# A change to a kernel

A Trainium2 kernel in raw Bass. Each change is traced through the code before it is run; then its result is given, and at the end why.

## The inputs

From the reference program:

~~~python
D_MODEL = 1024
BATCH = 1
SEQ = 256
DEPTH = 2
GRID_W = 64
CTX_LEN = 256
CHUNK = 64
SHORT_CONV = 3
GLA_HEADS = 4
GLA_DK = 128
GLA_DV = 256
GLA_GATE_RANK = 16
GLA_GATE_TAU = 16.0
SSD_HEADS = 16
SSD_HEADDIM = 64
SSD_STATE = 128
SSD_GROUPS = 2
DT_MIN = 0.001
DT_MAX = 0.1
CONF_CH = D_MODEL
CONF_KERNEL = 31
GDN_HEADS = 8
GDN_DK = 128
GDN_DV = 128
N_EXPERTS = 16
EC_CAPACITY = 2
EXPERT_FF = D_MODEL
GLA_QK = GLA_HEADS * GLA_DK
GLA_V = GLA_HEADS * GLA_DV
SSD_INNER = SSD_HEADS * SSD_HEADDIM
SSD_BC = SSD_GROUPS * SSD_STATE
GDN_QK = GDN_HEADS * GDN_DK
GDN_V = GDN_HEADS * GDN_DV
AB_SPLITS = (GLA_QK, GLA_QK, GLA_V, GLA_V, 2 * GLA_GATE_RANK, SSD_INNER, SSD_INNER, SSD_BC, SSD_BC, 2 * SSD_HEADS)
IN_AB = 2 * GLA_QK + 2 * GLA_V + 2 * GLA_GATE_RANK + 2 * SSD_INNER + 2 * SSD_BC + 2 * SSD_HEADS
AB_MIX = GLA_V + SSD_INNER
CD_SPLITS = (CONF_CH, CONF_CH, GDN_QK, GDN_QK, GDN_V, GDN_V, 2 * GDN_HEADS, 2 * GDN_HEADS)
CD_MIX = CONF_CH + GDN_V
~~~

The reference program's inputs, by name, type and shape:

~~~text
x: float32 [1, 256, 1024]
c: float32 [1, 1024]
ctx: float32 [1, 256, 1024]
c_ctx: float32 [1024]
mod_w: float32 [2, 1024, 6144]
mod_b: float32 [2, 6144]
norm1_g: float32 [2, 1024]
norm2_g: float32 [2, 1024]
ab_w_in: float32 [1, 1024, 5696]
ab_b_in: float32 [1, 5696]
ab_w_out: float32 [1, 2048, 1024]
ab_b_out: float32 [1, 1024]
gla_w_gate2: float32 [1, 2, 16, 512]
gla_b_gate2: float32 [1, 2, 512]
gla_norm_g: float32 [1, 1024]
ssd_conv_w: float32 [1, 3, 1536]
ssd_conv_b: float32 [1, 1536]
ssd_dt_bias: float32 [1, 2, 16]
ssd_a_log: float32 [1, 2, 16]
ssd_d: float32 [1, 16]
ssd_norm_g: float32 [1, 1024]
cd_w_in: float32 [1, 1024, 6176]
cd_b_in: float32 [1, 6176]
cd_w_out: float32 [1, 2048, 1024]
cd_b_out: float32 [1, 1024]
conf_dw_w: float32 [1, 31, 1024]
conf_dw_b: float32 [1, 1024]
conf_ln_g: float32 [1, 1024]
conf_ln_b: float32 [1, 1024]
gdn_conv_w: float32 [1, 3, 3072]
gdn_a_log: float32 [1, 2, 8]
gdn_dt_bias: float32 [1, 2, 8]
gdn_norm_g: float32 [1, 1024]
moe_router: float32 [2, 1024, 16]
moe_w1: float32 [2, 16, 1024, 1024]
moe_w3: float32 [2, 16, 1024, 1024]
moe_w2: float32 [2, 16, 1024, 1024]
final_norm_g: float32 [1024]
~~~

## The kernel

This version passes the check below. Parts that the changes do not touch are left out, as marked.

~~~python
from contextlib import ExitStack
import concourse.bass as bass
from concourse import mybir
ALU = mybir.AluOpType
ACT = mybir.ActivationFunctionType
F32 = mybir.dt.float32
I32 = mybir.dt.int32
BF16 = mybir.dt.bfloat16
AX = mybir.AxisListType
P = 128
D = 1024
KD = D // P
SEQ = 256
T = 2 * SEQ
NT = T // P
CH = 64
NC = T // CH
GH, GDV = 4, 256
SH = 16
CK = 31
GW, ROWS = 64, SEQ // 64
PADW = GW + CK - 1
E, CAP = 16, 32
Q = E // 4
TINY = 1e-30
COLS = [("mod_b0", 48), ("mod_b1", 48), ("norm1", 16), ("norm2", 16), ("final", 8), ("cvec", 16),
        ("ab_b", 45), ("ab_bout", 8), ("gla_bg", 8), ("gla_g", 8), ("ssd_cw", 36), ("ssd_cb", 12),
        ("ssd_g", 8), ("ssd_dtb", 1), ("ssd_alog", 1), ("cd_b", 49), ("cd_bout", 8), ("conf_w", 248),
        ("conf_b", 8), ("conf_g", 8), ("conf_bb", 8), ("gdn_cw", 72), ("gdn_g", 8), ("gdn_dtb", 1),
        ("gdn_alog", 1)]
COL_AT = {}
NCOLS = 0
for _name, _width in COLS:
    COL_AT[_name] = NCOLS
    NCOLS += _width
AB_GLA = [("small", 0)] + [("q", i) for i in range(4)] + [("k", i) for i in range(4)] \
    + [("v", i) for i in range(8)] + [("r", i) for i in range(8)]
AB_SSD = [("xs", i) for i in range(8)] + [("bm", 0), ("bm", 1), ("cm", 0), ("cm", 1)] + [("z", i) for i in range(8)]
CD_ALL = [("small", 0), ("gb", 0), ("ga", 0)]
for _i in range(8):
# ... lines 41 to 46 stand in the diff
    g = mod(0, 0)
    g += [("gla", 8 * i, 1) for i in range(4)]
    g += mod(0, 1)
    g += [("ssd", 8 * i, 1) for i in range(3)]
# ... lines 51 to 63 stand in the diff
             ("w3", 1, 0), ("w3", 1, 1), ("w2", 0, 0), ("w2", 1, 0), ("w2", 0, 1), ("w2", 1, 1)]
class Ring:
    def __init__(self):
        self.groups = weight_groups()
        self.first, self.at, self.landed = {}, {}, []
        total = [0] * RING
        for n, (stage, i, dmas) in enumerate(self.groups):
            self.at[stage, i] = n
            self.first.setdefault(stage, n)
            total[n % RING] += 16 * dmas
            self.landed.append(total[n % RING])
def hybrid_backbone(nc, A, out):
    rg = Ring()
    with ExitStack() as ctx:
        def sem(name):
            return ctx.enter_context(nc.semaphore(name))
        def sb(name, shape, dt=F32, stack=ctx):
            return stack.enter_context(nc.sbuf_tensor(name, shape, dt))
        bank01 = ctx.enter_context(nc.psum_tensor("bank01", [P, 2, 512], F32))
        bank23 = ctx.enter_context(nc.psum_tensor("bank23", [P, 2, 512], F32))
        ps = [bank01[:, 0, :], bank01[:, 1, :], bank23[:, 0, :], bank23[:, 1, :]] \
            + [ctx.enter_context(nc.psum_tensor(f"bank{i}", [P, 512], F32))[:, :] for i in range(4, 8)]
        ring = sb("ring", [P, RING, 4, 2048])
        x = sb("x", [P, KD, T])
        hT = sb("hT", [P, KD, T])
        cols = sb("cols", [P, NCOLS])
        modT = sb("modT", [P, 2, 12, 4, 2])
        afac = sb("afac", [P, 2, 2, KD, 2])
        ident = sb("ident", [P, P])
        ones = sb("ones", [P, P])
        m_far = sb("m_far", [P, 2, P], BF16)
        identb = sb("identb", [P, P], BF16)
        rst64 = sb("rst64", [P, T])
        rst128 = sb("rst128", [P, T])
        small = sb("small", [P, T])
        rstd = sb("rstd", [P, T])
        iota1 = sb("iota1", [P, CAP])
        gbias = sb("gbias", [P, KD, 2])
        act_c = sb("act_c", [P, KD, 32])
        mrow = sb("mrow", [P, 512])
        dsk = sb("dsk", [P, SH])
        def col(name, i=0, n=1):
            return cols[:, COL_AT[name] + i:COL_AT[name] + i + n]
        def mod(layer, part, k, s):
            return modT[:, layer, 2 * part + k // 4, k % 4, s:s + 1]
        with ExitStack() as st:
            mixA = sb("mixA", [P, 8, T], F32, st)
            with ExitStack() as s2:
                g_q = sb("g_q", [P, GH, T], F32, s2)
                g_k = sb("g_k", [P, GH, T], F32, s2)
                g_v = sb("g_v", [P, 8, NT, P], F32, s2)
                gcum = sb("gcum", [P, 8, T], F32, s2)
                ex = rstd
                e1 = sb("e1", [P, T], F32, s2)
                e3 = sb("e3", [P, T], F32, s2)
                qg = sb("qg", [P, T], F32, s2)
                attm = sb("attm", [P, 2, NT, P], F32, s2)
                egl = sb("egl", [P, 3, NC], F32, s2)
                m_gla = sb("m_gla", [P, 2, P], I32, s2)
                kk = x[:, 0:2, :]
                kdt = x[:, 2, :].rearrange("p (t d) -> p t d", d=P)
                sS = x[:, 4:8, :].rearrange("p a (b e) -> p (a b) e", b=2)
                ssq = sb("ssq", [P, 2, GH, 2], F32, s2)
                qg3 = sb("qg3", [P, T], F32, s2)
                gjunk = [x[:, 3, 0:GDV], x[:, 3, GDV:T]]
                w2p = kk.rearrange("p a (b c) -> p (a b) c", c=P)
                QG, K0, K1 = [qg[:, :], e1[:, :], qg3[:, :]], [kk[:, 0, :], e3[:, :]], [kk[:, 1, :], ex[:, :]]
                gz, gm, gu, gl = qg[:, :], attm[:, 0, :, :].rearrange("p t i -> p (t i)"), attm[:, 1, :, :].rearrange("p t i -> p (t i)"), ex[:, :]
            with ExitStack() as s2:
                zmix = sb("zmix", [P, 8, T], F32, s2)
                xs_t = sb("xs_t", [P, 8, NT, P], F32, s2)
                bmc = sb("bmc", [P, 2, T], F32, s2)
                cmc = sb("cmc", [P, 2, T], F32, s2)
                bm_t = sb("bm_t", [P, 2, NT, P], F32, s2)
                cpad = x[:, 0:3, :].rearrange("p a b -> p (a b)")[:, 0:4 * (SEQ + 2)].rearrange("p (a b c) -> p a b c", a=2, b=2)
                cacc = x[:, 4:6, :]
                s_in = sb("s_in", [P, 3, T], F32, s2)
                row1 = sb("row1", [P, T], F32, s2)
                sqb = sb("sqb", [P, T], F32, s2)
                dtT, acT, dtw, cdec, eal, albuf, nacT = [sb(f"ssd_g{i}", [P, NT, 64], F32, s2) for i in range(7)]
# ... lines 144 to 152 left out
        with ExitStack() as st:
# ... lines 154 to 158 left out
            gateT = sb("gateT", [P, 2, Q, SEQ], F32, st)
# ... lines 160 to 170 left out
            xg = [[xgs[:, b, s, :, :] for s in range(2)] for b in range(2)]
            yex = [pgate[:, s, :, :].rearrange("p a b -> p (a b)") for s in range(2)]
            sil = [small[:, :], mrow[:, :]]
        with ExitStack() as st:
            gluR = sb("gluR", [P, KD, ROWS, PADW], F32, st)
            og = sb("og", [P, KD, SEQ], F32, st)
            k_t = sb("k_t", [P, KD, NT, P], F32, st)
            q_t = sb("q_t", [P, KD, 2, P], F32, st)
            v_t = sb("v_t", [P, KD, NT, P], F32, st)
            wk = sb("wk", [P, 5, T], F32, st)
            gts = sb("gts", [P, 7, NT, 2, 8], F32, st)
            alogx = sb("alogx", [P, 1], F32, st)
            rkq = sb("rkq", [P, KD, 6], F32, st)
            onr = sb("onr", [P, KD, 2], F32, st)
            fmask = sb("fmask", [P, 6, 64], I32, st)
            hmask = sb("hmask", [P, 6, 64], I32, st)
            pmask = sb("pmask", [P, 5, 64], F32, st)
            emask = sb("emask", [P, 2, P], F32, st)
            trim = sb("trim", [P, 2, 64], F32, st)
            id64 = sb("id64", [P, 64], F32, st)
            conf = x[:, :, 0:SEQ]
            wkf = wk[:, :, :].rearrange("p a b -> p (a b)")
            cpad2 = wkf[:, 0:4 * (SEQ + 2)].rearrange("p (a b c) -> p a b c", a=2, b=2)
            cacc2 = wk[:, 3:5, :]
            gsig = [rstd[:, 256 * i:256 * i + 256] for i in range(2)]
            gval = [rst64[:, 256 * i:256 * i + 256] for i in range(2)]
            gcb = small[:, :]
            albuf2 = gts[:, 0:4, :, :, :].rearrange("p i t d h -> p i (t d h)")
            gcT, sT, negc, ekd, egl2, skT, ngcT = [gts[:, i, :, :, :] for i in range(7)]
            g_z, g_sp, g_u, g_l = [v[:, i, :, :].rearrange("p t c -> p (t c)") for v in (k_t, v_t) for i in (6, 7)]
            g_w = q_t[:, 6:8, :, :].rearrange("p h t c -> p (h t c)")
            def spaces(flat, *shapes):
                got, at = [], 0
                for n, width in shapes:
                    got.append([flat[:, at + width * i:at + width * i + width] for i in range(n)])
                    at += n * width
                return got
            lent = ring[:, rg.first["moe1"] % RING, :, :].rearrange("p j n -> p (j n)")
            glf = gluR[:, :, :, :].rearrange("p a b c -> p (a b c)")
            hTf = hT[:, :, :].rearrange("p a b -> p (a b)")
            [Yt], Hb, Fb, [Rs], K1t, qcs, Sg, rhs, vnk, vnc = spaces(
                lent, (1, 1024), (3, 512), (2, 512), (1, 512), (3, 512), (3, 512), (2, 128), (2, 128), (2, 128), (2, 128))
            kcs, es1 = spaces(hTf, (3, 1024), (1, 1024))
            es0, aqk, [qc] = spaces(glf, (1, 1024), (3, 512), (1, 256))
            [v1t] = spaces(wkf, (2, 512))
            csq = [kcs[2][:, 256 * i:256 * i + 256] for i in range(4)] + [es0[0][:, 256 * i:256 * i + 256] for i in range(4)]
            ES = [e.rearrange("p (d t c) -> p d t c", d=2, t=NT) for e in (es0[0], es1[0])]
            Yt = Yt.rearrange("p (d t c) -> p d t c", d=2, t=NT)
            Hb, Fb = [[v.rearrange("p (v t c) -> p v t c", v=2, t=NT) for v in b] for b in (Hb, Fb)]
            Rs = Rs.rearrange("p (v t c) -> p v t c", v=2, t=NT)
            U4, P4 = [b[:, :, 0:256].rearrange("p v (t c) -> p v t c", c=64) for b in (bank01, bank23)]
        landed = [sem(f"landed{i}") for i in range(RING)]
        w_used = sem("w_used")
        first_tiles = sem("first_tiles")
        early_in = sem("early_in")
        spare_in = sem("spare_in")
        consts_in = sem("consts_in")
        consts_made = sem("consts_made")
        S = {}
        def sg(name):
            if name not in S:
                S[name] = sem(name)
            return S[name]
        block = ctx.enter_context(nc.Block())
        def prime(eng, name):
            for _ in range(2):
                eng.drain().then_inc(sg(name), 1)
        def slot(n):
            return ring[:, n % RING, :, :]
        def load_experts(sp, first, layer):
            last = 12 * Q - 1
            for gi in range(12 * Q):
                n = first + gi
                if gi == RING:
                    sp.wait_ge(sg("x_ready"), 2 * layer + 1)
                    if layer:
                        for b in range(2):
                            sp.dma_start(xgs[:, b, 0, :, :].rearrange("p k c -> p (k c)"),
                                         A["moe_w"][layer, gi, :, 1024 * b:1024 * b + 1024]).then_inc(spare_in, 16)
                        sp.dma_start(htok[:, 0:2, :].rearrange("p t n -> p (t n)"), A["moe_w"][layer, gi, :, 2048:4096]).then_inc(spare_in, 16)
# ... lines 251 to 260 stand in the diff
                layer, r = int(stage[3]), int(stage[4])
                sp.dma_start(ring[:, s, :, :].rearrange("p g n -> p (g n)"), A["mod_w"][layer, r, i]).then_inc(landed[s], 16)
            elif stage in ("gla", "ssd", "cd"):
                w = A["cd_w"] if stage == "cd" else A["ab_w"]
                base, count = {"gla": (0, 25), "ssd": (25, 20), "cd": (0, 49)}[stage]
                m = min(8, count - i)
                if stage == "gla" and i == 0:
                    sp.dma_start(ring[:, s, :, :].rearrange("p a (b n) -> p (a b) n", b=2)[:, 0:2, :],
                                 w[0:2].rearrange("c p n -> p c n")).then_inc(first_tiles, 16)
                    sp.dma_start(ring[:, s, :, :].rearrange("p a (b n) -> p (a b) n", b=2)[:, 2:8, :],
                                 w[2:8].rearrange("c p n -> p c n")).then_inc(landed[s], 16)
                    return
                sp.dma_start(ring[:, s, :, :].rearrange("p a (b n) -> p (a b) n", b=2)[:, 0:m, :],
                             w[base + i:base + i + m].rearrange("c p n -> p c n")).then_inc(landed[s], 16)
            elif stage in ("about", "cdout"):
                w = A["ab_wo"] if stage == "about" else A["cd_wo"]
                sp.dma_start(ring[:, s, :, :], w[i:i + 4].rearrange("c p n -> p c n")).then_inc(landed[s], 16)
        GLA_KINDS = {"small": ("plain", False, True), "q": ("plain", False, True), "k": ("plain", False, True),
                     "v": ("plain", True, True), "r": ("silu", False, True)}
        SSD_KINDS = {"z": ("silu", False, True), "xs": ("conv", True, True), "bm": ("conv", True, True),
                     "cm": ("conv", False, True)}
        CD_KINDS = {"small": ("plain", False, True), "gb": ("gate", False, False), "ga": ("glu", False, False),
                    "og": ("silu", False, False), "q": ("conv", True, False), "k": ("conv", True, True), "v": ("conv", True, True)}
        counts = {"tile": 0, "turn": 0, "conv": 0}
        def plan(stage, tiles, kinds, bias, bias0):
            made = []
            for j, (kind, i) in enumerate(tiles):
                how, turn, both = kinds[kind]
                made.append(dict(group=rg.at[stage, j - j % 8], place=j % 8, kind=kind, i=i, how=how,
                                 no=counts["tile"], last=j % 8 == 7 or j == len(tiles) - 1,
                                 turn=counts["turn"] if turn else None, conv=counts["conv"] if how == "conv" else None,
                                 c0=0 if both else SEQ, bias=col(bias, bias0 + j)))
                counts["tile"] += 1
                counts["turn"] += turn
                counts["conv"] += how == "conv"
            return made
        PLAN = {"gla": plan("gla", AB_GLA, GLA_KINDS, "ab_b", 0), "ssd": plan("ssd", AB_SSD, SSD_KINDS, "ab_b", len(AB_GLA)),
                "cd": plan("cd", CD_ALL, CD_KINDS, "cd_b", 0)}
        def conv_pad(p):
            return (cpad2 if p["group"] >= rg.first["cd"] else cpad)[:, p["conv"] % 2]
        def conv_sum(p):
            return (cacc2 if p["group"] >= rg.first["cd"] else cacc)[:, p["conv"] % 2, :]
        def turn_source(p):
            if p["kind"] == "bm":
                return bmc[:, p["i"], :]
            if p["how"] == "conv":
                return conv_sum(p)
            return e1[:, :] if p["turn"] % 2 == 0 else e3[:, :]
        counts_ssd = 1 + max(p["turn"] for p in PLAN["ssd"] if p["turn"] is not None)
        conv_turn = [p["turn"] for made in PLAN.values() for p in made if p["conv"] is not None]
        SSD_ITEMS = [(g, d, i) for g in range(2) for i in range(3) for d in range(2)]
        SSD_KV = {z: v for v, z in enumerate([-4, -2, 0, 2, 4, 6, 13, 15, 17, 19, 21, 23])}
        SSD_ACC = {z: v for v, z in enumerate([-2, 0, 2, 4, 6, 8, 16, 17, 19, 21, 23, 25])}
        SSD_EVAC = {9: [0], 10: [1], 12: [2], 16: [3], 26: [4], 27: [5], 28: [6], 32: [7]}
        def ssd_order(d, i):
            return (1, 0, 3, 2)[i] if d else i
        def gla_kv_at(c):
            return ps[2 + 2 * (c % 2) + c // 4][:, 256 * (c // 2 % 2):256 * (c // 2 % 2) + 256]
        def heads(ap):
            return ap.rearrange("p (c a b) -> p c a b", a=2, b=64)
        def edge(d):
            return P - 1 if d == 0 else 0
        def used(layer, q, gi):
            return rg.first[f"moe{layer}"] + 12 * q + gi + 1
        def norm_bank(i):
            return ps[7] if i % 2 or i == 0 else ps[0]
        def out_scaled_at(layer, c):
            return (k_t[:, c % 2, :, :].rearrange("p t c -> p (t c)") if layer else s_in[:, c % 2, :])
        def gathered(layer, streams, q, b):
            return 16 * layer + 2 * len(streams) * q + b
        @block.sync
        def _(sp):
            sp.dma_start(cols[:, :], A["cols"]).then_inc(consts_in, 16)
            sp.dma_start(x[:, :, :], A["xT"].rearrange("(k p) t -> p k t", p=P)).then_inc(consts_in, 16)
            for n, (stage, i, dmas) in enumerate(rg.groups):
                if stage in ("moe0", "moe1"):
                    if i == 0:
                        if stage == "moe1":
                            sp.wait_ge(sg("gdn_O"), KD)
                        load_experts(sp, n, int(stage[3]))
                    continue
                if n >= RING:
                    sp.wait_ge(w_used, n - RING + 1)
                load_group(sp, n, stage, i)
            for half in range(2):
                sp.wait_ge(sg("out_ready"), half + 1)
                sp.dma_start(out.rearrange("(k p) t -> p k t", p=P)[:, 4 * half:4 * half + 4, :],
                             hT[:, 4 * half:4 * half + 4, SEQ:T]).then_inc(sg("out_written"), 16)
            sp.wait_ge(sg("out_written"), 32)
        @block.tensor
        def _(pe):
            mm = nc.tensor.matmul
            def group_in(n):
                pe.wait_ge(landed[n % RING], rg.landed[n])
# ... lines 355 to 357 left out
            def modulation_rows(layer, r):
                first = rg.first[f"mod{layer}{r}"]
# ... lines 360 to 363 left out
                for kh in range(2):
# ... lines 365 to 373 left out
                    last.then_inc(w_used, 1)
# ... lines 375 to 419 left out
            def project(made, lag=2, gates=None, ready=None, between=None):
                for j in range(len(made) + lag):
                    if between is not None:
                        between(j)
                    if j < len(made):
# ... lines 425 to 427 left out
                        elif p["no"] == 2 or p["place"] == 0:
# ... lines 429 to 438 left out
                        if p["last"]:
                            pe.drain().then_inc(w_used, 1)
# ... lines 441 to 519 left out
            def ssd():
                tiles = [slice(t * P, (t + 1) * P) for t in range(NT)]
                def spreads(k, hp):
# ... lines 523 to 526 left out
                    for d in range(2):
# ... lines 528 to 530 left out
                        elif u == 2:
# ... lines 532 to 601 left out
            def gdn():
# ... lines 603 to 607 left out
                def level_r(p, l):
# ... lines 609 to 612 left out
                    for d in range(2):
                        for t in range(NT):
# ... lines 615 to 619 left out
                            else:
                                to, of = half[d], half[1 - d]
                                last = mm(U4[to, d, t, :], S[of, d, t, to], H[of, 1, t, :], start=True, stop=True,
                                          skip_group_check=True, tile_position=(64 - 64 * d, 64 * d))
                    last.then_inc(sg("gdn_R"), 1)
                def level_p(p, l):
# ... lines 626 to 630 left out
                    elif p > 0:
# ... lines 632 to 814 left out
            def out_projection_cd():
                first = rg.first["cdout"]
                def chunk(c, k0):
                    if c % 4 == 0 and k0 == 0:
                        group_in(first + c // 4)
                    w = slot(first + c // 4)[:, c % 4, :].rearrange("p (k c) -> p k c", k=16)
                    if k0 == 0 and c >= 4:
                        pe.wait_ge(sg("out_scaled"), 8 + c - 3)
                    for k in range(k0, k0 + 8):
# ... lines 824 to 826 left out
                    if k0 == 8:
                        last.then_inc(sg("out_done"), 1)
                        if c % 4 == 3:
                            pe.drain().then_inc(w_used, 1)
# ... lines 831 to 847 left out
            def out_projection_ab():
                first = rg.first["about"]
                def chunk(c, k0):
                    if c % 4 == 0 and k0 == 0:
                        group_in(first + c // 4)
                    w = slot(first + c // 4)[:, c % 4, :].rearrange("p (k c) -> p k c", k=16)
                    if k0 == 0:
# ... lines 855 to 857 left out
                    for k in range(k0, k0 + 8):
# ... lines 859 to 861 left out
                    if k0 == 8:
                        last.then_inc(sg("out_done"), 1)
                        if c % 4 == 3:
                            pe.drain().then_inc(w_used, 1)
# ... lines 866 to 868 left out
                mm(ps[4], ones[:, :], squared[3], start=False, stop=True).then_inc(sg("ssd_sums"), 1)
                for c in range(1, 4):
                    chunk(c, 0)
                for c in range(4):
                    chunk(c, 8)
                for c in range(4, 8):
                    chunk(c, 0)
                    chunk(c, 8)
                norm_sum(1, 7, T)
            def route(layer, streams):
                tiles = [t for t in range(NT) if t // 2 in streams]
                c0 = tiles[0] * P
                def turn_tokens(i, t):
                    for half in range(2):
                        m = 2 * i + half + 8 * layer
                        if i >= 1:
                            pe.wait_ge(sg("htok_copied"), m - 1)
                        for k in range(4):
                            last = nc.tensor.transpose(ps[1 + half][:, k * P:(k + 1) * P],
                                                       hT[:, 4 * half + k, t * P:(t + 1) * P], ident[:, :])
                        last.then_inc(sg("htok_turned"), 1)
                if layer:
                    keep_warm(16, 5)
                pe.wait_ge(sg("router_in"), 16 * (layer + 1))
                for k in range(KD):
                    pe.wait_ge(sg("h_ready"), 8 * (2 * layer + 1) + k + 1)
                    last = mm(ps[0][0:E, c0:T], router[:, k, :], hT[:, k, c0:T], start=(k == 0), stop=(k == KD - 1))
                last.then_inc(sg("logits"), 1)
                turn_tokens(0, tiles[0])
                pe.wait_ge(sg("logits_copied"), layer + 1)
                for t in tiles:
                    last = nc.tensor.transpose(ps[3][:, E * t:E * t + E], lgT[:, t * P:(t + 1) * P], ident[0:E, 0:E])
                last.then_inc(sg("logits_turned"), 1)
                if layer == 0:
                    modulation_turn(1, 0)
                for i, t in enumerate(tiles):
                    if i:
                        turn_tokens(i, t)
                keep_warm(6 if layer else 2, 5)
                pe.wait_ge(sg("affinities"), 2 * layer + 1)
                for tt in range(2):
                    last = nc.tensor.transpose(ps[3][0:48, tt * P:(tt + 1) * P], affc[:, tt, :], ident[:, :])
                last.then_inc(sg("aff_turned"), 1)
                keep_warm(26, 5)
                pe.wait_ge(sg("affinities"), 2 * layer + 2)
                for tt in range(2):
                    last = nc.tensor.transpose(ps[4][:, 48 * tt:48 * tt + 48], pickw[:, 1, tt * P:(tt + 1) * P], ident[0:48, 0:48])
                last.then_inc(sg("aff_turned"), 1)
            def experts(layer, streams):
                first = rg.first[f"moe{layer}"]
                def gather(q, b):
                    if q >= Q or b >= 2 * len(streams):
                        return
                    half, s = b // len(streams), streams[b % len(streams)]
                    no = gathered(layer, streams, q, b)
                    if b >= 2:
                        pe.wait_ge(sg("moe_xg"), no - 1)
                    elif q > 0:
                        pe.wait_ge(sg("moe_added"), 8 * (Q * layer + q - 1))
                    for k in range(4):
                        ch = (4 * half + k) * P
                        for tt in range(2):
                            last = mm(ps[(4, 7)[b % 2]][:, k * P:(k + 1) * P], htok[:, 2 * s + tt, ch:ch + P], pick[:, s, tt, P * q:P * q + P],
                                      start=(tt == 0), stop=(tt == 1), skip_group_check=True)
                    last.then_inc(sg("gathered"), 1)
                def piece(g, n, i):
                    if g == 12 * Q - 1 and i < 8:
                        return early[:, 512 * i:512 * i + 512]
                    if layer and g == RING and i < 4:
                        return xgs[:, i // 2, 0, 4 * (i % 2):4 * (i % 2) + 4, :].rearrange("p k c -> p (k c)")
                    if layer and g == RING and i < 8:
                        return htok[:, (i - 4) // 2, 512 * (i % 2):512 * (i % 2) + 512]
                    if layer and g == RING and i < 12:
                        return pick[:, 0, i - 8, :] if i < 10 else gateT[:, 0, 2 * (i - 10):2 * (i - 10) + 2, :].rearrange("p q c -> p (q c)")
                    return ring[:, n % RING, :, :].rearrange("p a (b n) -> p (a b) n", b=4)[:, i, :]
                def product(q, gi, kh, lhs, banks):
                    g = 12 * q + gi
                    n = first + g
                    if g == 12 * Q - 1:
                        pe.wait_ge(early_in, 16 * (layer + 1))
# ... lines 949 to 961 stand in the diff
                    for s in streams:
                        for b in range(4):
                            last = nc.tensor.transpose(ps[bank + s][:, b * P:(b + 1) * P],
                                                       hid[s][:, 512 * hf + b * P:512 * hf + b * P + P], ident[:, :])
                    last.then_inc(sg("moe_turned"), 1)
                def scatter(q, steps):
                    if q < 0:
                        return
                    done = Q * layer + q
                    if q == 0 and steps[0] == 0:
                        pe.wait_ge(sg("routed"), layer + 1)
                    for dt in steps:
                        if dt % 4 == 0:
                            pe.wait_ge(sg("moe_ycopied"), 2 * done + dt // 4 + 1)
                        if 8 * done + dt >= 2:
                            pe.wait_ge(sg("moe_added"), 8 * done + dt - 1)
                        for s in streams:
                            last = mm(ps[(4, 7)[dt % 2]][:, 256 * s:256 * s + 256], yex[s][:, dt * P:(dt + 1) * P],
                                      gateT[:, s, q, :], start=True, stop=True, skip_group_check=True)
                        last.then_inc(sg("moe_sum"), 1)
                def turn_gates(u):
                    if u >= 2 * len(streams):
                        return
                    s, half = streams[u // 2], u % 2
                    pe.wait_ge(sg("picks"), 2 * layer + 2)
                    if u >= 2:
                        pe.wait_ge(sg("gates_copied"), 4 * layer + u - 1)
                    for r in range(2):
                        for tt in range(2):
                            last = nc.tensor.transpose(ps[5 + half][:, 256 * r + P * tt:256 * r + P * tt + P],
                                                       pgate[:, s, tt, (2 * half + r) * P:(2 * half + r + 1) * P], ident[:, :])
                    last.then_inc(sg("gates_turned"), 1)
                ns = len(streams)
                keep_warm(6 if layer else 10, 5)
                pe.wait_ge(sg("picks"), 2 * layer + 1)
                pe.wait_ge(sg("htok_copied"), 8 * layer + 4 * ns)
                for b in range(ns):
                    gather(0, b)
                for q in range(Q):
                    n = 2 * (Q * layer + q)
                    pe.wait_ge(sg("moe_xg"), gathered(layer, streams, q, ns))
                    if n:
                        pe.wait_ge(sg("moe_tcopied"), n)
                    product(q, 0, 0, xg[q % 2], 0)
                    scatter(q - 1, (0, 1))
                    if q == 0:
                        for b in range(ns, 2 * ns):
                            gather(0, b)
                        turn_gates(0)
                        turn_gates(1)
                    pe.wait_ge(sg("moe_xg"), gathered(layer, streams, q + 1, 0))
                    product(q, 1, 1, xg[q % 2], 0)
                    scatter(q - 1, (2, 3))
                    if q == 0:
                        turn_gates(2)
                        turn_gates(3)
                    if n:
                        pe.wait_ge(sg("moe_ycopied"), n)
                    product(q, 2, 0, xg[q % 2], 2)
                    scatter(q - 1, (4, 5))
                    product(q, 3, 1, xg[q % 2], 2)
                    scatter(q - 1, (6, 7))
                    pe.wait_ge(sg("moe_silu"), n + 1)
                    product(q, 4, 0, xg[q % 2], 0)
                    product(q, 5, 1, xg[q % 2], 0)
                    if q == 0:
                        pe.wait_ge(sg("gates_copied"), 4 * layer + 2 * ns)
                    turn(q, 0, 5)
                    product(q, 6, 0, xg[q % 2], 2)
                    gather(q + 1, 0)
                    product(q, 7, 1, xg[q % 2], 2)
                    gather(q + 1, 1)
                    pe.wait_ge(sg("moe_tcopied"), n + 1)
                    product(q, 8, 0, hidT, 5)
                    gather(q + 1, 2)
                    turn(q, 1, 0)
                    product(q, 9, 0, hidT, 2)
                    gather(q + 1, 3)
                    pe.wait_ge(sg("moe_tcopied"), n + 2)
                    product(q, 10, 1, hidT, 5)
                    product(q, 11, 1, hidT, 2)
                for dt in range(KD):
                    scatter(Q - 1, (dt,))
# ... lines 1045 to 1075 left out
        def _(act):
# ... lines 1077 to 1133 left out
            def project(made, dest, conv_bias=None, gates=False, between=None):
                def finish_conv(p):
                    c = p["conv"]
                    act.wait_ge(sg("conv_done"), c + 1)
                    to = conv_sum(p)[:, p["c0"]:T] if dest(p) is None else dest(p)
                    A_(to, conv_sum(p)[:, p["c0"]:T], ACT.Silu, bias=conv_bias(p)).then_inc(sg("conv_silu"), 1)
# ... lines 1140 to 1142 left out
                for j, p in enumerate(made):
                    bank, c0 = ps[p["no"] % 4], p["c0"]
                    act.wait_ge(sg("proj_done"), p["no"] + 1)
                    if p["how"] == "conv":
# ... lines 1147 to 1150 left out
                        if p["group"] >= rg.first["cd"]:
# ... lines 1152 to 1155 left out
                    elif p["how"] in ("gate", "glu"):
# ... lines 1157 to 1163 left out
                    elif p["turn"] is not None:
# ... lines 1165 to 1333 left out
            def experts(layer, streams):
                def gather(q, b):
                    if q >= Q or b >= 2 * len(streams):
# ... lines 1337 to 1341 left out
                def gate(q, hf):
                    n = 2 * (Q * layer + q) + hf
                    act.wait_ge(w_used, used(layer, q, 4 * hf + 1))
# ... lines 1345 to 1349 left out
                def turned(q, hf):
                    act.wait_ge(sg("moe_turned"), 2 * (Q * layer + q) + hf + 1)
# ... lines 1352 to 1354 left out
                def result(q, hd):
                    act.wait_ge(w_used, used(layer, q, 10 + hd))
                    if layer + q:
                        act.wait_ge(sg("moe_sum"), 8 * (Q * layer + q))
# ... lines 1359 to 1363 left out
                for q in range(Q):
# ... lines 1365 to 1375 left out
                for dt in range(KD):
                    act.wait_ge(sg("moe_added"), 8 * (Q * layer + Q - 1) + dt + 1)
# ... lines 1378 to 1453 left out
            def dest(p):
# ... lines 1455 to 1458 left out
                if p["how"] == "conv" and (p["kind"] == "xs" or p["group"] >= rg.first["cd"]):
# ... lines 1460 to 1463 left out
            act.dma_start(dsk[:, :], A["ssd_d"].broadcast_to([P, SH])).then_inc(consts_in, 16)
# ... lines 1465 to 1467 left out
            act.dma_start(w2p[:, :, :], A["w2p"]).then_inc(consts_in, 16)
# ... lines 1469 to 1471 left out
            act.dma_start(router[:, :, :], A["router"][0]).then_inc(sg("router_in"), 16)
# ... lines 1473 to 1477 left out
            act.dma_start(x[:, :, :], A["xT"].rearrange("(k p) t -> p k t", p=P)).then_inc(sg("x_again"), 16)
# ... lines 1479 to 1487 left out
            act.dma_start(router[:, :, :], A["router"][1]).then_inc(sg("router_in"), 16)
# ... lines 1489 to 1496 left out
        def _(dve):
# ... lines 1498 to 1560 left out
            def project(made, dest, taps=None, gates=False, between=None):
# ... lines 1562 to 1574 left out
                for j in range(len(made) + 2):
# ... lines 1576 to 1581 left out
                    if j < len(made) and made[j]["how"] == "conv":
                        p = made[j]
                        c, s0 = p["conv"], p["c0"] // SEQ
                        if p["kind"] == "k" and p["i"] == 0 and p["group"] >= rg.first["cd"]:
# ... lines 1586 to 1596 left out
                        to = conv_sum(p)[:, p["c0"]:T].rearrange("p (s t) -> p s t", t=SEQ)
                        w, pad = taps(p), conv_pad(p)
                        V.tensor_scalar(to, pad[:, s0:2, 1:SEQ + 1], w[1], None, ALU.mult)
                        dve.drain()
                        V.scalar_tensor_tensor(to, pad[:, s0:2, 0:SEQ], w[0], to, ALU.mult, ALU.add)
                        dve.drain()
                        V.scalar_tensor_tensor(to, pad[:, s0:2, 2:SEQ + 2], w[2], to, ALU.mult, ALU.add).then_inc(sg("conv_done"), 1)
# ... lines 1604 to 1675 left out
            def gdn():
# ... lines 1677 to 1694 left out
                def level(p, l):
# ... lines 1696 to 1699 left out
                    for mask, to, name in ((hmask, Hb[(l + 1) % 3], "gdn_H"), (fmask, Fb[p % 2], "gdn_F")):
                        V.copy_predicated(to, mask[:, l, :].unsqueeze(1).unsqueeze(1).broadcast_to([P, 2, NT, 64]), P4).then_inc(sg(name), 1)
                def first_level(n):
# ... lines 1703 to 1706 left out
                    for mask, to, name in ((hmask, Hb[1], "gdn_H"), (fmask, Fb[n % 2], "gdn_F")):
                        for hf in range(2):
                            r = half[hf]
                            S = ES[n % 2][r, ::(1, -1)[hf], :, r]
                            last = V.copy_predicated(to[r, :, :, :], mask[r, 0, :].unsqueeze(1).unsqueeze(1).broadcast_to([64, 2, NT, 64]), S)
# ... lines 1712 to 1912 left out
            def experts(layer, streams):
                def hidden(q, hf):
                    dve.wait_ge(w_used, used(layer, q, 4 * hf + 3))
                    dve.wait_ge(sg("moe_silu"), 2 * (Q * layer + q) + hf + 1)
# ... lines 1917 to 1919 left out
                def add(q, steps):
                    if q < 0:
                        return
                    for dt in steps:
                        dve.wait_ge(sg("moe_sum"), 8 * (Q * layer + q) + dt + 1)
# ... lines 1925 to 1929 left out
                for q in range(Q):
# ... lines 1931 to 1934 left out
                add(Q - 1, range(KD))
                dve.drain().then_inc(sg("x_ready"), 1)
            def softplus_head(rows, u, w, to):
# ... lines 1938 to 1940 left out
                V.tensor_scalar(to[rows], w[rows], -1.0, TINY, ALU.add, ALU.add)
                dve.drain()
                V.reciprocal(to[rows], to[rows])
                dve.drain()
                V.tensor_tensor(to[rows], to[rows], u[rows], ALU.mult)
            def softplus_end(rows, z, u, l, to):
                dve.wait_ge(sg("sp_ln"), 1 if rows.start else 2)
                dve.drain()
                V.scalar_tensor_tensor(to[rows], l[rows], TINY, to[rows], ALU.add, ALU.mult)
                dve.drain()
                V.scalar_tensor_tensor(to[rows], z[rows], 0.0, to[rows], ALU.max, ALU.add)
# ... lines 1952 to 2084 left out
            def dest(p):
                if p["group"] >= rg.first["cd"]:
# ... lines 2087 to 2120 left out
        def _(pool):
# ... lines 2122 to 2165 left out
            def gdn_masks():
# ... lines 2167 to 2180 left out
                for l in range(6):
# ... lines 2182 to 2193 left out
                    to = pmask[:, max(l - 1, 0), :]
                    if b < 64:
                        for odd in range(2):
                            cut = [v.rearrange("p (n o c) -> p n o c", o=2, c=b)[:, :, odd, :] for v in (to, near, trim[:, 1 - odd, :])]
                            G.tensor_tensor(cut[0], cut[1], cut[2], ALU.mult)
                    else:
                        for odd, r in enumerate((slice(0, 64), slice(64, 128))):
                            G.tensor_tensor(to[r, :], near[r, :], trim[r, 1 - odd, :], ALU.mult)
# ... lines 2202 to 2206 left out
                    G.tensor_tensor(m, m, to, ALU.mult)
# ... lines 2208 to 2210 left out
            def gdn():
# ... lines 2212 to 2218 left out
                pool.wait_ge(w_used, rg.at["cd", 48] + 1)
# ... lines 2220 to 2229 left out
                def values(p, d):
# ... lines 2231 to 2234 left out
                    to = v1t[p % 2].rearrange("p (t c) -> p t c", c=P) if d else v_t[:, p, :, :]
                    last = G.tensor_tensor(to, v_t[:, p, :, :], sT[:, :, d, p:p + 1].broadcast_to([P, NT, P]), ALU.mult)
# ... lines 2237 to 2339 left out
def pack_experts(np, a):
    got = np.empty((2, 4, len(MOE_ORDER), P, 4, 4, 512), np.float32)
    for gi, (name, half, kh) in enumerate(MOE_ORDER):
        w = np.asarray(a["moe_" + name]).reshape(2, 4, 4, KD, P, D)
        got[:, :, gi] = w[:, :, :, 4 * kh:4 * kh + 4, :, 512 * half:512 * half + 512].transpose(0, 1, 4, 3, 2, 5)
# ... lines 2345 to 2348 left out
def lay_out(np, a):
# ... lines 2350 to 2352 left out
    return {
# ... lines 2354 to 2363 left out
        "moe_w": pack_experts(np, a),
# ... lines 2365 to 2379 left out
~~~

## The check

Each version is built for the chip and then run in the instruction-level simulator with its race detector on. The run must end, and the outputs must be finite and agree with the reference within bounds. A version can fail by a data race, a semaphore race, a deadlock, NaN or inf, wrong values, a read of memory that it has not written, or a refusal by the build. The simulator fills memory that was never written with NaN and refuses most reads of bytes that still belong to an earlier tile.

## Change 1, to the kernel above

~~~diff
--- before.py
+++ after.py
@@ -41,6 +41,10 @@
     CD_ALL += [(k, _i + 1) for k in ("gb", "ga") if _i < 7] + [(k, _i) for k in ("k", "v", "q", "og")]
 CONF_STEPS = [(0, 7), (7, 13), (13, 19), (19, 25), (25, 31)]
 CD_MODS = {2: 1, 4: 2}
+def moe_loads(layer, gi):
+    if gi == 12 * Q - 1:
+        return 2
+    return 4 if RING <= gi < 2 * RING and not (layer and gi == RING) else 1
 def weight_groups():
     def mod(layer, r):
         return [(f"mod{layer}{r}", i, 1) for i in range(2)]
@@ -51,13 +55,13 @@
     g += mod(0, 2)
     g += [("about", 4 * i, 1) for i in range(2)]
     g += mod(1, 0)
-    g += [("moe0", i, 1) for i in range(12 * Q)]
+    g += [("moe0", i, moe_loads(0, i)) for i in range(12 * Q)]
     for i in range(7):
         if i in CD_MODS:
             g += mod(1, CD_MODS[i])
         g += [("cd", 8 * i, 1)]
     g += [("cdout", 4 * i, 1) for i in range(2)]
-    g += [("moe1", i, 1) for i in range(12 * Q)]
+    g += [("moe1", i, moe_loads(1, i)) for i in range(12 * Q)]
     return g
 RING = 3
 MOE_ORDER = [("w1", 0, 0), ("w1", 0, 1), ("w3", 0, 0), ("w3", 0, 1), ("w1", 1, 0), ("w1", 1, 1),
@@ -251,10 +255,15 @@
                         sp.dma_start(pick[:, 0, :, :].rearrange("p a c -> p (a c)"), A["moe_w"][layer, gi, :, 4096:5120]).then_inc(spare_in, 16)
                         sp.dma_start(gateT[:, 0, :, :].rearrange("p q c -> p (q c)"), A["moe_w"][layer, gi, :, 5120:6144]).then_inc(spare_in, 16)
                     sp.dma_start(early[:, :], A["moe_w"][layer, last, :, 0:4096]).then_inc(early_in, 16)
-                sp.wait_ge(w_used, n - RING + 1)
                 k0 = 4096 if gi == last else 6144 if layer and gi == RING else 0
-                sp.dma_start(ring[:, n % RING, :, :].rearrange("p j n -> p (j n)")[:, k0:8192],
-                             A["moe_w"][layer, gi, :, k0:8192]).then_inc(landed[n % RING], 16)
+                width = (8192 - k0) // moe_loads(layer, gi)
+                for c in range(k0, 8192, width):
+                    if width == 2048 and gi != last and c < 6144:
+                        sp.wait_ge(sg("quarter_used"), 3 * RING * layer + 3 * (gi - RING) + c // 2048 + 1)
+                    else:
+                        sp.wait_ge(w_used, n - RING + 1)
+                    sp.dma_start(ring[:, n % RING, :, :].rearrange("p j n -> p (j n)")[:, c:c + width],
+                                 A["moe_w"][layer, gi, :, c:c + width]).then_inc(landed[n % RING], 16)
         def load_group(sp, n, stage, i):
             s = n % RING
             if stage.startswith("mod"):
@@ -949,13 +958,17 @@
                     if layer and g == RING:
                         pe.wait_ge(spare_in, 80)
                     for k in range(4):
-                        if k == (2 if g == 12 * Q - 1 else 3 if layer and g == RING else 0):
+                        if g == 12 * Q - 1 and k >= 2:
+                            pe.wait_ge(landed[n % RING], rg.landed[n] - 16 * (3 - k))
+                        elif g < 12 * Q - 1 and k == (3 if layer and g == RING else 0):
                             pe.wait_ge(landed[n % RING], rg.landed[n])
                         for s in streams:
                             for j in range(4):
                                 last = mm(ps[banks + s][32 * j:32 * j + 32, :], lhs[s][:, 4 * kh + k, 32 * j:32 * j + 32],
                                           piece(g, n, 4 * k + j), start=(kh == 0 and k == 0), stop=(kh == 1 and k == 3),
                                           tile_position=(0, 32 * j))
+                        if g < RING and k < 3:
+                            last.then_inc(sg("quarter_used"), 1)
                     last.then_inc(w_used, 1)
                 def turn(q, hf, bank):
                     pe.wait_ge(sg("moe_hid"), 2 * (Q * layer + q) + hf + 1)
~~~

### Trace

1. The diff, hunk by hunk.
 - Hunk 1 adds `moe_loads(layer, gi)`: 2 for gi 47, 4 for gi 3..5 except layer 1 gi 3, else 1 (RING = 3, Q = 4).
 - Hunk 2 puts that count into `weight_groups()`, so `Ring` builds `rg.landed` from it.
 - Hunk 3 replaces one expert DMA per group by a loop over column pieces into `ring[:, n % RING]`, waiting on the new `quarter_used` or on `w_used`. Each piece increments `landed[n % RING]` by 16.
 - Hunk 4 changes the `landed` waits of `product` for g 47 and adds `quarter_used` increments for g 0..2, k 0..2.

2. Do the DMA counts match `rg.landed`? `width = (8192 - k0) // moe_loads(layer, gi)`.
 - gi 0: k0 0, width 8192, one DMA.
 - gi 3, layer 0: width 2048, pieces at 0, 2048, 4096, 6144, four DMAs.
 - gi 3, layer 1: k0 6144, loads 1, width 2048, one piece at 6144.
 - gi 4 and 5: four pieces in both layers.
 - gi 20: one DMA.
 - gi 47: k0 4096, width 2048, pieces at 4096 and 6144, two DMAs.

 All agree with `total[n % RING] += 16 * dmas`, so full-value waits can be reached. RING is defined further down the module than `moe_loads`, but it is read at call time, and `weight_groups()` is called only from `Ring()` inside the kernel.

3. Do the `quarter_used` numbers line up? The producer is `if g < RING and k < 3: last.then_inc(sg("quarter_used"), 1)`, giving three per group, nine per layer. In layer 0, g 0 k 0 makes the value 1, g 1 k 0 makes 4, and g 2 k 2 makes 9. The consumer asks for `3 * RING * layer + 3 * (gi - RING) + c // 2048 + 1`: gi 3 c 0 asks 1; gi 4 c 0 asks 4; gi 5 c 4096 asks 9. In layer 1, g 0 makes 10, 11, 12, which nothing waits for because gi 3 loads only c 6144. Then gi 4 c 0 asks 9 + 3 + 1 = 13, which is g 1 k 0. Every wait names the matching quarter, and only PE increments.

4. Does a quarter match the bytes read? `piece` returns 512-column pieces of index 4k + j, so quarter k covers columns 2048k to 2048k + 2047 of the slot's 8192. That is the DMA's `[c:c + width]` with c = 2048k. `last` is the final matmul of quarter k, over all streams and j. The Trainium skill's TensorE page states that MATMULs start and complete in program order, so this increment covers all earlier reads of that quarter. Quarter 3 (c 6144) waits on `w_used >= n - RING + 1`, incremented after k 3. No write overtakes a read here.

5. Could quarter DMAs of group n satisfy PE's earlier wait for group n - 3 on the same `landed` semaphore? The first such DMA is issued after `quarter_used` for k 0 of group n - 3. PE reaches that only after `pe.wait_ge(landed[n % RING], rg.landed[n])` at k 0 of group n - 3, since g 0..2 takes the `elif` with k == 0. The old wait is therefore already past. The wait of g 3..5 asks for all four DMAs (64 above the previous total), which no partial set can meet. For layer 1 g 3 the wait stands at k 3, for a single DMA. Closed for these groups.

6. Can the new waits block for ever? SP waits for gi 3 c 0 on PE's g 0, whose load SP issued already; gi 4 waits on g 1 and gi 5 on g 2, also loaded by then. The quarter increments come before the `w_used` increment that the older code waited for, so SP is released no later. The `x_ready` wait, the spare loads and the `early` load keep their places at gi 3. In `sp`, `sg("gdn_O")` still precedes the moe1 loads that overwrite `lent`. Groups gi 0..2 have width 8192 and keep the `w_used` wait. No cycle appears.

7. The last group. For gi 47, `width == 2048 and gi != last` is false, so both pieces take `sp.wait_ge(w_used, n - RING + 1)`. The second wait asks for the same value as the first, so it passes immediately. Two DMAs, columns 4096..6143 and 6144..8191, go out back to back, both with `.then_inc(landed[n % RING], 16)`. Let B be the slot's total before group 47. PE has already waited for B at g 44, and w_used shows g 44 is finished. Then `rg.landed[n]` = B + 32.

8. What does PE wait for there? `if g == 12 * Q - 1 and k >= 2: pe.wait_ge(landed[n % RING], rg.landed[n] - 16 * (3 - k))`. At k 2 the value is B + 16, then quarter 2 is read from columns 4096..6143. At k 3 the value is B + 32. So k 2 takes B + 16 to mean the first DMA has landed.

9. Is that meaning guaranteed? Both DMAs come from SP's queue and are in flight together, with no wait between them on the first one's completion. The skill's DMA page says that a DMA's 16 is a sum of separate increments from engines that finish independently, that completion is not FIFO per issuing engine, and that with two DMAs in flight on one semaphore a wait for the first's 16 can pass before it has fully landed. For example, 15 increments of the first and one of the second give B + 16 while one engine's partitions of quarter 2 are stale. Could something order them? The only waits on SP between the issues are on `w_used`, already satisfied; PE's k 0 and k 1 read `early` under `early_in`, which is another semaphore. No printed line orders the first completion ahead of the second's increments.

10. Is the last wait (k 3, B + 32) sound? Both DMAs must have finished, so it is. Compare the first group of stage gla, which also splits its load but gives the early part its own semaphore `first_tiles`; its `landed` wait is then for a single DMA. `spare_in` is waited for at 80, the full sum of its five DMAs. The B + 16 wait is the one that stops at an intermediate count of concurrent DMAs.

11. Other operands: the DMAs are 128-partition plain copies from SP, within 8192 columns; the matmul operands are unchanged; no space is added apart from one semaphore. `last` at k 3 carries only `w_used`, so no instruction receives both increments.

12. Weighing: the quarter releases are correct in count, bytes and order. The intermediate wait on `landed` at g 47, k 2, first met in layer 0 and repeated in layer 1, can be met by increments from either of two unordered DMAs. That is first a semaphore race; the stale read of quarter 2 would be its consequence. The forecast is that the race detector stops on that wait. The remaining doubt is whether the detector treats two DMAs of one queue as ordered.

Verdict before the run: it fails with a semaphore race (chance of passing: 10 in 100).

### Result

The version failed with a semaphore race.

~~~text
SemaphoreRace: PE (I-4056) waits for semaphore $101 landed1 >= 400, which can be met by SP (I-201) (incremented it to 400) and also by SP (I-203) (incremented it to 416): on hardware the wait may pass after either.
~~~

## Trying a fix

Step 9 found this fault. With B = 384 at layer 0, slot 1 (n = 64), PE's k 2 wait is the message's 400; SP's I-201 and I-203 are the two last-group DMAs, reaching 400 and 416. The first half needs its own semaphore, and `landed` must count only the second.

~~~diff
--- before.py
+++ after.py
@@ -43,6 +43,4 @@
 CD_MODS = {2: 1, 4: 2}
 def moe_loads(layer, gi):
-    if gi == 12 * Q - 1:
-        return 2
     return 4 if RING <= gi < 2 * RING and not (layer and gi == RING) else 1
 def weight_groups():
@@ -257,5 +255,5 @@
                     sp.dma_start(early[:, :], A["moe_w"][layer, last, :, 0:4096]).then_inc(early_in, 16)
                 k0 = 4096 if gi == last else 6144 if layer and gi == RING else 0
-                width = (8192 - k0) // moe_loads(layer, gi)
+                width = 2048 if gi == last else (8192 - k0) // moe_loads(layer, gi)
                 for c in range(k0, 8192, width):
                     if width == 2048 and gi != last and c < 6144:
@@ -264,5 +262,6 @@
                         sp.wait_ge(w_used, n - RING + 1)
                     sp.dma_start(ring[:, n % RING, :, :].rearrange("p j n -> p (j n)")[:, c:c + width],
-                                 A["moe_w"][layer, gi, :, c:c + width]).then_inc(landed[n % RING], 16)
+                                 A["moe_w"][layer, gi, :, c:c + width]).then_inc(
+                                     sg("last_in") if gi == last and c == k0 else landed[n % RING], 16)
         def load_group(sp, n, stage, i):
             s = n % RING
@@ -959,7 +958,7 @@
                         pe.wait_ge(spare_in, 80)
                     for k in range(4):
-                        if g == 12 * Q - 1 and k >= 2:
-                            pe.wait_ge(landed[n % RING], rg.landed[n] - 16 * (3 - k))
-                        elif g < 12 * Q - 1 and k == (3 if layer and g == RING else 0):
+                        if g == 12 * Q - 1 and k == 2:
+                            pe.wait_ge(sg("last_in"), 16 * (layer + 1))
+                        elif k == (3 if g == 12 * Q - 1 or layer and g == RING else 0):
                             pe.wait_ge(landed[n % RING], rg.landed[n])
                         for s in streams:
~~~

In each layer the k 2 wait now counts one DMA on `last_in`, 16 then 32, and the k 3 wait counts one DMA on `landed`. `moe_loads` gives 1 for gi 47, so later totals follow. The layer 1 DMA is issued long after the layer 0 wait. One more semaphore is used; the remaining risk is a fault in layer 1 that the first stop hid. Chance of passing: 92 in 100.

The patched version passed the check.

The run confirms the repair in both layers, though not on a chip. The patch cures the fault: at k 2 PE waits for the one DMA on `last_in`, and at k 3 for the full `landed` value. It adds no wait to SP, so both pieces may still be in flight together and the quarter releases stay. It gives up only one more semaphore, and no hidden layer 1 fault appeared.

## Why change 1 failed

The deciding rule is from the Trainium skill's DMA page: the 16 SDMA engines finish independently, so with two DMAs in flight on one semaphore an intermediate count does not tell whose data has landed. Before the change these lines had one DMA for gi 47 and a wait for its full value. A chip could read stale weights: that page reports such stale reads on trn2. This kernel was not run on one.

The trace in hindsight. The forecast was right, and steps 8 and 9 decided it. The DMA counts of step 2, the `quarter_used` values 1 to 18 behind step 3, and the five `spare_in` DMAs (80) of step 10 hold on recounting. Step 12's doubt, whether the detector orders two DMAs of one queue, is settled for these two increments of `landed`: it named both SP instructions. The stale read was not seen, as the run stopped at the race; it stays a possible consequence on a chip. The quarter releases of steps 3 to 6 are kept by the patched version, which passed.

To carry over. When one load is split into several DMAs on one semaphore, check any wait for less than the sum of those in flight: such a wait does not say which piece has landed, even when one queue issued them in order.
